# A change to a kernel

A Trainium2 kernel in raw Bass. Each change is traced through the code before it is run; then its result is given, and at the end why.

## The inputs

From the reference program:

~~~python
D_MODEL = 1024
BATCH = 1
SEQ = 512
DEPTH = 2
N_MIXERS = 2
N_HGRN_LAYERS = (DEPTH + 1) // 2
N_ATTN_LAYERS = DEPTH // 2
HGRN_EXPAND = 128
HGRN_HEADS = D_MODEL // HGRN_EXPAND
HGRN_KEY_DIM = HGRN_EXPAND
HGRN_VAL_DIM = D_MODEL // HGRN_HEADS
HGRN_QK_WIDTH = HGRN_HEADS * HGRN_KEY_DIM
HGRN_V_WIDTH = HGRN_HEADS * HGRN_VAL_DIM
HGRN_IN_WIDTH = 2 * HGRN_QK_WIDTH + 2 * HGRN_V_WIDTH
HGRN_CHUNK = 64
ATTN_HEAD_DIM = 128
DILATED_GROUPS = ((128, 1), (512, 4), (2048, 16))
HEADS_PER_GROUP = 4
N_GROUPS = len(DILATED_GROUPS)
ATTN_HEADS = HEADS_PER_GROUP * N_GROUPS
ATTN_WIDTH = ATTN_HEADS * ATTN_HEAD_DIM
ROPE_THETA = 10000.0
D_FF = ((8 * D_MODEL // 3 + 255) // 256) * 256
NORM_EPS = 1e-6
DEPTH_2 = 1
D_RNN = D_MODEL
RG_HEADS = 4
RG_BLOCK = D_RNN // RG_HEADS
RG_C = 8.0
CONV4_WIDTH = 4
D_CONV = D_MODEL
CONV3_WIDTH = 3
D_FF_2 = ((8 * D_MODEL + 3 * 256 - 1) // (3 * 256)) * 256
PLE_DIM = 256
EPS = 1e-6
W_IN = sum(IN_SPLITS)
_drawn_inputs = setup_inputs
def setup_inputs(seed=0):
    out = dict(first_inputs(seed))
    for name, value in second_inputs(seed + 1).items():
        if name != "x":
            out[name + "_2"] = value
    return out
def setup_inputs(seed=0):
    import zlib
    import numpy as np
    out = dict(_drawn_inputs(seed))
    spreads = {}
    factors = {'hgrn_out_norm': 3.08,
     'b_rg_r_2': 61.482,
     'b_rg_i_2': 32.893,
     'g_ple_2': 7.301,
     'norm_ffn': 3.586,
     'attn_w_qkv': 3.229,
     'attn_w_out': 3.226}
    for name, (base, spread) in spreads.items():
        noise = np.random.default_rng([zlib.crc32(name.encode()), seed]).standard_normal(out[name].shape)
        drawn = base * np.exp(spread * noise) if base else spread * noise
        out[name] = __import__('jax').numpy.asarray(drawn.astype(out[name].dtype))
    for name, factor in factors.items():
        out[name] = (out[name] * factor).astype(out[name].dtype)
    return out
~~~

## The kernel

This version passes the check below. Parts that the changes do not touch are left out, as marked.

~~~python
from contextlib import ExitStack
import numpy as np
import concourse.bass as bass
from concourse import mybir
F32 = mybir.dt.float32
F32R = mybir.dt.float32r
U8 = mybir.dt.uint8
ALU = mybir.AluOpType
ACT = mybir.ActivationFunctionType
AX_X = mybir.AxisListType.X
P = 128
S = 512
DM = 1024
KC = DM // P
DFF = 2816
FT = DFF // P
TT = S // P
HG = 8
AH = 12
GH = 4
# ... lines 21 to 26 stand in the diff
MASKED = -1e30
RG_C = 8.0
V_NORM = 0
V_LB = V_NORM + 9 * KC
V_HG = V_LB + 3 * KC
V_C4W = V_HG + 1
# ... lines 33 to 38 left out
def panel_plan():
    at, first = 0, {}
# ... lines 41 to 50 left out
def group_plan():
    at, first = 0, {}
    for name, n in (("f", 4), ("q", 4), ("i", 4), ("g", 4), ("hgrn_out", 4),
# ... lines 54 to 57 left out
                    ("up2", FT), ("down2", 4), ("ple", 4), ("gate", 4)):
        first[name] = at
        at += n
    return first
SQ0 = [KC * m for m in range(5)] + [KC * (m + 1) for m in range(5, 8)]
# ... lines 63 to 68 stand in the diff
STEPS = len(LEVELS) + 1
def mixer_order():
    f, q, i, g = PAN["f"], PAN["q"], PAN["i"], PAN["g"]
    order = [f, q, i, i + 1, i + 2, i + 3]
    for k in range(1, PAIRS):
        order += [f + k, q + k, g + k - 1]
    return order + [g + PAIRS - 1]
MIX = mixer_order()
HOUT = len(MIX)
# ... lines 78 to 83 left out
class Chain:
    def __init__(self, eng, sem):
        self.eng, self.sem, self.base, self.k, self.i, self.per = eng, sem, 0, 0, None, 0
    def now(self):
        return self.base + self.k if self.i is None else self.per * self.i + (self.base + self.k)
    def step(self, ins):
        ins.then_inc(self.sem, 1)
        self.k += 1
    def settle(self):
        self.eng.wait_ge(self.sem, self.now())
# ... lines 94 to 105 left out
def build(nc, wall, x_t, p_t, vecs_d, ident_d, cs_d, lmask_d, amask_d, sel_d, out_t):
    with ExitStack() as ctx:
        UNIT = 4 * S
        def sb(name, shape, dt=F32):
            return ctx.enter_context(nc.sbuf_tensor(name, shape, dt))
        def sem(name):
            return ctx.enter_context(nc.semaphore(name))
        h = sb("h", [P, KC, S])
        raw = sb("raw", [P, 2, PANEL])
# ... lines 115 to 121 stand in the diff
        ssq2 = sb("ssq2", [P, S])
# ... lines 123 to 129 stand in the diff
        lb = sb("lb", [P, 6, KC])
        spl = sb("spl", [P, 6, KC])
        lmask = sb("lmask", [P, len(LEVELS) + 1, P], U8)
        amask = sb("amask", [P, 4, P])
        region["sel"] = (nc.sbuf_base + 31) // 32 * 32
        sel = sb("sel", [P, GH, P])
        mst = sb("mst", [P, AH, TT])
# ... lines 137 to 144 left out
        def place(name, where, unit, shape, dt=F32):
            return nc.alloc_sbuf_tensor_at(name, shape, dt, offset=region[where] + int(unit * UNIT))
# ... lines 147 to 155 left out
        key = [place(f"key{e}", "a", 20 + 2 * e, [P, 2 * S]) for e in range(2)]
        decay = [place(f"decay{e}", "a", 24 + 2 * e, [P, 2 * S]) for e in range(2)]
        val = place("val", "a", 28, [P, TT, DM])
        gate = place("gate", "a", 36, [P, 4, S])
        scores_of_pair = [place(f"score_pair{e}", "a", 40 + 2 * e, [P, 2 * S]) for e in range(2)]
# ... lines 161 to 184 left out
        asq = place("asq", "a", 40, [P, 2, S])
        gel = place("gel", "a", 42, [P, 2, S])
# ... lines 187 to 192 stand in the diff
        MS = PB[4]
        def pair(g):
            return PB[2 * (g % 2)], PB[2 * (g % 2) + 1]
        def token_bank(n_th, t):
            return PB[6 + t] if n_th == 0 and t < 2 else PB[(2, 3, 6, 7)[t]] if n_th == 2 else PB[t]
# ... lines 198 to 211 left out
        dve_chain = sem("dve_chain")
        masks_ready = sem("masks_ready")
# ... lines 214 to 219 stand in the diff
        rstd_ready = sem("rstd_ready")
        gains_joined = sem("gains_joined")
# ... lines 222 to 236 left out
        gate_ready = sem("gate_ready")
# ... lines 238 to 246 left out
        lev_free = sem("lev_free")
# ... lines 248 to 251 left out
        ket_ready = sem("ket_ready")
        kv_done = sem("kv_done")
# ... lines 254 to 259 stand in the diff
        oh_ready = sem("oh_ready")
        rot_ready = sem("rot_ready")
# ... lines 262 to 315 left out
        def vec(first, j):
            return vecs[:, first + j:first + j + 1]
        def vec_i(first, i, step, s):
            return vecs[:, bass.ds(i * step + (first + s), 1)]
        def span_of(l):
            return 1 << (l - 1)
        def decay_at(p, l):
# ... lines 323 to 325 left out
            at = 2 * S - 4 * S // m
            return decay[p % 2][:, at:at + 2 * S // m]
        def halves_of(t, l):
            m = span_of(l)
            b = t.rearrange("p (n c) -> p n c", c=2 * m)
            return b[:, :, 0:m], b[:, :, m:2 * m]
# ... lines 332 to 338 left out
        def level_bank(l):
            return PB[5 + l % 2]
        def ends_of(p, l):
            t = decay_at(p, l).rearrange("p (n two) -> p n two", two=2)
            to = [P, S // span_of(l), span_of(l)]
            return t[:, :, 0:1].to_broadcast(to), t[:, :, 1:2].to_broadcast(to)
        def tail_bank(hd):
            return PB[5] if hd == HG - 1 else PB[7]
        def root_bank(hd):
            return PB[6] if hd == HG - 1 else MS
        def key_bank(hd):
            return PB[hd - 1] if hd >= HG - 2 else tail_bank(hd)
        def root_of(hd):
            return rstd if hd == HG - 1 else rstd2
# ... lines 353 to 399 left out
        def _(sp):
# ... lines 401 to 424 left out
            sp.dma_start(ident[:], ident_d).then_inc(const_loaded, 16)
# ... lines 426 to 438 left out
            sp.dma_start(un[:], p_t.rearrange("(k p) s -> p k s", p=P)).then_inc(p_loaded, 16)
            load_panels(PAN["down2"] + 4, PAN["ple"])
            for p in range(PAN["ple"], PAN["end"]):
                at = PAN["end"] - 1 if p == PAN["ple"] else p - 1
                sp.wait_ge(lo_ready, p - 1)
                sp.dma_start(raw[:, p % 2, :], wall[at]).then_inc(raw_loaded[p % 2], 16)
# ... lines 445 to 454 left out
        def _(pool):
# ... lines 456 to 470 left out
            def lo_piece(p, a, b):
                s = p % 2
                if a == 0:
                    pool.wait_ge(hi_ready, p + 1)
                for k in range(a, b):
                    c = slice(k * S, (k + 1) * S)
                    ins = nc.gpsimd.tensor_tensor(w_lo[:, s, c], raw[:, s, c], w_hi[:, s, c].bitcast(F32), ALU.subtract)
                if b == 4:
                    ins.then_inc(lo_ready, 1)
# ... lines 480 to 488 left out
            def fold_keys(p, l):
                pool.wait_ge(lev_done, 2 * STEPS * p + 2 * l + 2)
                if l > 1:
                    pool.wait_ge(decay_made, (STEPS - 1) * p + l - 1)
                low = halves_of(key[p % 2], l)[0]
                nc.gpsimd.tensor_tensor(low, low, ends_of(p, l)[1], ALU.mult).then_inc(kend_ready, 1)
            nc.gpsimd.memset(ones[:], 1.0).then_inc(consts_ready, 1)
# ... lines 496 to 504 left out
            pool.wait_ge(sum_added, 6)
            lo_piece(1, 0, 4)
            lo_piece(2, 0, 4)
            lo_piece(3, 0, 4)
            decays(0)
            for n in range(4, 6):
# ... lines 511 to 521 stand in the diff
                    lo_piece(8 + 3 * p, 2, 4)
                    fold_keys(p, 5)
                    decays(p + 1)
                    fold_keys(p, 6)
# ... lines 526 to 533 stand in the diff
                pool.wait_ge(rstd_out, t + 1)
                pool.wait_ge(h_ready, KC * 7 + 10)
                for j in range(OUT_SPLIT, KC):
# ... lines 537 to 539 left out
        def _(act):
            ch = Chain(act, act_chain)
            def af(out, in_, func, **k):
                return nc.scalar.activation(out, in_, func, **k)
            def conv(p, i=None, step=2):
# ... lines 545 to 549 left out
                else:
                    act.wait_ge(raw_loaded[s], i * (8 * step) + 16 * (p // 2 + s))
                    act.wait_ge(panel_done, i * step + (p - 1))
                af(w_hi[:, s, :], raw[:, s, :], ACT.Copy).then_inc(hi_ready, 1)
            def squares(m, j):
# ... lines 555 to 557 left out
                for a in range(2 if m == TWIN else 1):
                    n = SQ0[m] + (2 * j + a if m == TWIN else j)
                    if n >= 2:
                        act.wait_ge(sum_added, n - 1)
                    k = {"scale": vec(GAIN[m], j)} if a else {}
                    af(sq[:, n % 2, :], h[:, j, :], ACT.Square, **k).then_inc(sq_ready, 1)
            def gain_of(m, j):
                return vec(GAIN[m] + (KC if m == TWIN else 0), j)
            def upper(m, j):
                if m == 0:
                    if j:
                        act.wait_ge(x_loaded[j // 2], 16)
                else:
                    act.wait_ge(h_ready, KC * (m - 1 if m <= TWIN else m) + j + 1)
# ... lines 572 to 577 stand in the diff
                    ch.link(af(rstd2[:], MS[:], ACT.Ln, bias=eps[:, 0:1], scale=1.0 / DM))
                    af(rstd2[:], rstd2[:], ACT.Exp, scale=-0.5).then_inc(r4_ready, 1)
                    act.wait_ge(t5_ready, 1)
                    ch.link(af(rstd[:], sq[:, 0, :], ACT.Ln, bias=eps[:, 0:1], scale=1.0 / DM))
                    af(rstd[:], rstd[:], ACT.Exp, scale=-0.5).then_inc(r5_ready, 1)
                    return
                ch.step(af(rstd[:], MS[:], ACT.Ln, bias=eps[:, 0:1], scale=1.0 / DM))
# ... lines 585 to 587 left out
                af(rstd[:], rstd[:], ACT.Exp, scale=-0.5).then_inc(rstd_ready, 1)
# ... lines 589 to 596 left out
            def residual(p0, per, m, ahead=False):
                for q in range(4):
# ... lines 599 to 602 left out
                    for j in (2 * q, 2 * q + 1):
                        upper(m, j)
                    if not (ahead and q < 2):
# ... lines 606 to 611 stand in the diff
                    if s == 0:
                        norm_scale(m)
                    act.wait_ge(sgin_ready, FT * f + s + 1)
                    af(sq[:, s, :], sq[:, s, :], ACT.Silu).then_inc(sg_ready, 1)
                with act.Fori(0, FT // 2 - 1) as i:
                    for s in range(2):
                        conv(PAN[f"up{f}"] + s + 4, i)
                        act.wait_ge(sgin_ready, i * 2 + (FT * f + s + 3))
                        af(sq[:, s, :], sq[:, s, :], ACT.Silu).then_inc(sg_ready, 1)
# ... lines 621 to 623 left out
            def first_upper(n):
                a, b = FIRST_CUTS[n], FIRST_CUTS[n + 1]
                act.wait_ge(first_loaded[n], 16)
                af(w_hi[:, 0, a * HALF:b * HALF], raw[:, 0, a * HALF:b * HALF], ACT.Copy).then_inc(first_hi, 1)
# ... lines 628 to 641 left out
            af(lb[:, 0:3, :], lb[:, 0:3, :], ACT.Exp).then_inc(lb_exp, 1)
            af(spl[:, 1, :], spl[:, 1, :], ACT.Exp).then_inc(lam_exp, 1)
# ... lines 644 to 651 left out
            def gates(p):
                act.wait_ge(gin_ready, p + 1)
                t = gate[:, 2 * p % 4:2 * p % 4 + 2, :]
                af(t, t, ACT.Silu).then_inc(gate_ready, 1)
# ... lines 656 to 670 left out
            def keys_by_token(hd):
                act.wait_ge(ket_done, hd + 1)
                if hd:
                    act.wait_ge(kv_done, hd if hd < HG - 1 else hd - 1)
                af(keys_turned(hd), key_bank(hd)[:, 0:3 * P].rearrange("p (c d) -> p c d", d=P), ACT.Copy)\
                    .then_inc(ket_ready, 1)
            def head_squares(hd):
                act.wait_ge(o_done, hd + 1)
# ... lines 679 to 692 stand in the diff
            def tail(hd, step):
                if step == 0:
                    keys_by_token(hd)
                elif step == 2:
                    head_squares(hd)
                elif step == 3:
                    root(hd)
            for p in range(PAIRS):
                if p:
                    conv(7 + 3 * p)
# ... lines 703 to 709 stand in the diff
                        sigmoids(p + 1)
                    if p < PAIRS - 1 and l == 5:
                        conv(9 + 3 * p)
                        queries(p + 1)
            keys_by_token(HG - 2)
            keys_by_token(HG - 1)
# ... lines 716 to 725 left out
            def exps(hd):
                act.wait_ge(max_ready, hd + 1)
                r = 4 * (hd % 2)
                for n in range(TT):
# ... lines 730 to 732 left out
                    if hd < GH and n:
                        ins = af(s_ab[1][:, n, :], s_ab[1][:, n, :], ACT.Exp, bias=cols[:, r + 1, n:n + 1],
                                 scale=ATT_SCALE, accum_out=cols[:, r + 3, n:n + 1])
# ... lines 736 to 742 left out
            def halves(g, t):
                for c in range(2):
                    bank = qk_banks(g, t)[c]
                    act.wait_ge(qk_ready, 4 * g + t)
                    af(rot[0:64, c, :], bank[64:128, :], ACT.Copy)
                    af(rot[64:128, c, :], bank[0:64, :], ACT.Copy).then_inc(rot_ready, 1)
# ... lines 749 to 766 left out
            def weighted_upper(hd):
                act.wait_ge(prod_ready, hd + 1)
                af(ao_hi[:, hd, :], factor_bank(hd)[:], ACT.Copy).then_inc(aohi_ready, 1)
# ... lines 770 to 806 left out
            af(erow[:], erow[:], ACT.Exp, scale=ATT_SCALE).then_inc(row_exp, 1)
# ... lines 808 to 813 left out
            for g in range(3):
                act.wait_ge(fac_made, g + 1)
                af(fac[0:GH, g, :], erow[:, g, :], ACT.Copy).then_inc(fac_upper, 1)
# ... lines 817 to 837 left out
            for t in range(4):
                for c in range(2):
                    j = 2 * t + c
                    act.wait_ge(rx_scaled, j + 1)
                    af(x4[:, j, :], rx_banks(t)[c][:], ACT.Identity, scale=vec(V_C4W + 3 * KC, j),
                       bias=vec(V_C4B, j)).then_inc(rx_tapped, 1)
                if t < 3:
                    conv(PAN["rx"] + t + 3)
                for j in (2 * t, 2 * t + 1):
                    act.wait_ge(x4_made, j + 1)
                    af(x4_hi[:, j, :], x4[:, j, :], ACT.Copy).then_inc(x4_upper, 1)
# ... lines 849 to 852 left out
            for s in range(2):
                for q in range(4):
# ... lines 855 to 858 left out
                    for c in range(2):
# ... lines 860 to 862 left out
                        else:
                            if j >= 2:
                                act.wait_ge(xi_ready, j - 1)
                            af(un[:, c, :], rg_banks(q)[c][:], ACT.Sigmoid, bias=vec(V_BI, j)).then_inc(ig_ready, 1)
# ... lines 867 to 878 left out
            for j in range(KC):
# ... lines 880 to 882 left out
                af(sq[:, s, :], rr[:, j, :], ACT.Tanh, scale=spl[:, 0, j:j + 1]).then_inc(decay_ready, 1)
                af(asq[:, s, :], rr[:, j, :], ACT.Exp, scale=spl[:, 5, j:j + 1]).then_inc(decay_ready, 1)
                af(rr[:, j, :], rr[:, j, :], ACT.Exp, scale=spl[:, 4, j:j + 1]).then_inc(decay_ready, 1)
                conv(PAN["bg"] + j + 2)
                act.wait_ge(bin_ready, j + 1)
                af(un[:, s, :], un[:, s, :], ACT.Tanh, scale=0.5).then_inc(sgc_ready, 1)
# ... lines 889 to 893 left out
            for j in range(KC):
# ... lines 895 to 898 left out
                af(sq[:, s, :], sq[:, s, :], ACT.Gelu_apprx_tanh).then_inc(gel_ready, 1)
                af(un[:, s, :], un[:, s, :], ACT.Tanh, scale=0.5).then_inc(gel_ready, 1)
# ... lines 901 to 903 left out
                af(m_hi[:, j, :], un[:, s, :], ACT.Copy, scale=0.5).then_inc(mhi_ready, 1)
# ... lines 905 to 919 left out
            for q in range(3):
                if q < 2:
                    conv(PAN["gate"] + q + 2)
                for c in range(2):
                    j = 2 * q + c
                    act.wait_ge(pin_ready, j + 1)
                    af(sgate[:, j, :], sgate[:, j, :], ACT.Tanh, scale=0.5).then_inc(sgate_ready, 1)
# ... lines 927 to 929 left out
            def part_gate(t, c):
                act.wait_ge(pin_ready, 6 + 2 * t + c + 1)
                x = sgate[:, 6 + c, tokens(t)]
                af(x, x, ACT.Tanh, scale=0.5).then_inc(sgate_ready, 1)
# ... lines 934 to 939 left out
            def last_factor(t):
                af(sum_bank(t)[:, tokens(t)], rstd[:, tokens(t)], ACT.Exp, scale=-0.5).then_inc(rstd_ready, 1)
            def last_factor_out(t):
                act.wait_ge(rstd_ready, 8 + t)
                af(rstd[:, tokens(t)], rstd[:, tokens(t)], ACT.Exp, scale=-0.5).then_inc(rstd_out, 1)
# ... lines 945 to 963 left out
        def _(dve):
            ch = Chain(dve, dve_chain)
            tt, ts, stt = nc.vector.tensor_tensor, nc.vector.tensor_scalar, nc.vector.scalar_tensor_tensor
            cp = nc.vector.tensor_copy
            def lower(m, j):
                dve.wait_ge(uhi_ready, KC * m + j + 1)
                stt(u_lo[:, j, :], h[:, j, :], vec(GAIN[m] + (KC if m == TWIN else 0), j), u_hi[:, j, :].bitcast(F32),
                    ALU.mult, ALU.subtract).then_inc(u_ready, 1)
            def sums(m, j):
                for a in range(2 if m == TWIN else 1):
# ... lines 974 to 978 left out
                    else:
                        dve.wait_ge(sum_added, n)
                        ins = tt(total[:], total[:], sq[:, n % 2, :], ALU.add)
                    ins.then_inc(sum_added, 1)
            def residual(p0, g0, per, r, m):
                for q in range(4):
# ... lines 985 to 989 left out
                    dve.sem_inc(group_free, 1)
                    for c in range(2):
# ... lines 992 to 997 stand in the diff
                dve.wait_ge(ready, before + 2)
                dve.sem_inc(group_free, 1)
            def ffn(f, r, m):
                dve.wait_ge(rstd_ready, m + 1)
                with dve.Fori(0, FT // 2) as i:
                    ch.enter(i, 4)
                    for s in range(2):
                        g = GRP[f"up{f}"] + s
                        dve.wait_ge(panel_done, i * 2 + (PAN[f"up{f}"] + s + 1))
                        tt(sq[:, s, :], pair(g)[0][:], rstd[:], ALU.mult).then_inc(sgin_ready, 1)
                        tt(un[:, s, :], pair(g)[1][:], rstd[:], ALU.mult).then_inc(group_free, 1)
# ... lines 1009 to 1012 left out
                        tt(act_lo[:, i * 2 + s, :], un[:, s, :], act_hi[:, i * 2 + s, :].bitcast(F32),
                           ALU.subtract).then_inc(act_ready, 1)
                ch.leave(FT // 2)
                if f == 2:
                    dve.wait_ge(p_loaded, 16)
                    ch.link(cp(p_hi[:], un[:]))
                    tt(p_lo[:], un[:], p_hi[:].bitcast(F32), ALU.subtract).then_inc(pf_ready, 1)
# ... lines 1020 to 1036 left out
            tt(twin, vecs[:, GAIN[TWIN]:GAIN[TWIN] + KC], twin, ALU.mult).then_inc(gains_joined, 1)
# ... lines 1038 to 1062 left out
            def keys(p):
# ... lines 1064 to 1066 left out
                ts(key[p % 2][:], forget[:], -1.0, 1.0, ALU.mult, ALU.add).then_inc(key_ready, 1)
# ... lines 1068 to 1072 left out
            def first_decay(p):
                dve.wait_ge(query_ready, p + 1)
                if p > 1:
                    dve.wait_ge(o_done, 2 * p - 2)
# ... lines 1077 to 1084 left out
            def gate_in(p):
                n = at_g(p)
                dve.wait_ge(panel_done, n + 1)
                both_scaled(n, gate[:, 2 * p % 4:2 * p % 4 + 2, :].rearrange("p c s -> p (c s)"), gin_ready, p)
            def take_products(p, a):
                n = 2 * STEPS * p + a
# ... lines 1091 to 1098 stand in the diff
                dve.wait_ge(lev_free, n)
                bank = level_bank(l)[:].rearrange("p (a n c) -> p a n c", a=2 * TT, c=span_of(l))
                nc.vector.copy_predicated(later_half(scores_of_pair[p % 2][:], l), level_mask(l), bank)\
                    .then_inc(lev_free, 2)
            def chunk_states(hd):
                bank, to = tail_bank(hd), states_of(hd)
# ... lines 1105 to 1107 left out
                if hd:
                    dve.wait_ge(o_done, hd if hd < HG - 1 else hd - 1)
                ch.link(cp(to[:, 0, :], bank[:, 0:P]))
                for c in range(1, 3):
                    ins = stt(to[:, c, :], to[:, c - 1, :], ends[:, c:c + 1], bank[:, c * P:(c + 1) * P],
                              ALU.mult, ALU.add)
# ... lines 1114 to 1126 stand in the diff
                tt(o_lo[:, hd, :], out, o_hi[:, hd, :].bitcast(F32), ALU.subtract).then_inc(oh_ready, 1)
# ... lines 1128 to 1135 stand in the diff
            keys(0)
            first_decay(0)
# ... lines 1138 to 1147 left out
            ch.link(stt(spl[:, 0, :], spl[:, 3, :], 2.0, spl[:, 0, :], ALU.mult, ALU.add))
            ch.link(ts(spl[:, 0, :], spl[:, 0, :], RG_C, None, ALU.mult))
            ts(spl[:, 4, :], spl[:, 0, :], -1.0, None, ALU.mult)
# ... lines 1151 to 1172 stand in the diff
                        elif l == 3:
                            forgets(p + 1)
                        elif l == 5:
                            keys(p + 1)
                            query_in(p + 1)
                        elif l == 7:
# ... lines 1179 to 1191 stand in the diff
                for c in range(2):
                    j = (t // 2) * AH + GH * g + 2 * (t % 2) + c
                    dve.wait_ge(rot_ready, 2 * (4 * g + t) + c + 1)
                    bank = qk_banks(g, t)[c][:]
                    ch.step(tt(bank, bank, cs[:, 0, :], ALU.mult))
# ... lines 1197 to 1206 left out
            def maxima(hd):
# ... lines 1208 to 1210 left out
                bank = score_bank(hd)[:].rearrange("p (n c) -> p n c", c=P)
# ... lines 1212 to 1284 left out
            def weighted(hd):
                dve.wait_ge(fac_done, hd + 1)
                dve.wait_ge(oraw_ready, hd + 1)
                bank = factor_bank(hd)[:]
                tt(bank, o_raw[:, hd, :], bank, ALU.mult).then_inc(prod_ready, 1)
# ... lines 1290 to 1301 left out
            tt(sq[:, 0, :], sq[:, 0, :], PB[5][:], ALU.mult).then_inc(t5_ready, 1)
# ... lines 1303 to 1328 left out
            def x4_lower(t):
                for j in (2 * t, 2 * t + 1):
                    dve.wait_ge(x4_upper, j + 1)
                    tt(x4_lo[:, j, :], x4[:, j, :], x4_hi[:, j, :].bitcast(F32), ALU.subtract).then_inc(x4_ready, 1)
# ... lines 1333 to 1339 left out
            for j in range(KC):
# ... lines 1341 to 1344 left out
                stt(h[:, j, :], h[:, j, :], vec(GAIN[TWIN], j), rstd2[:], ALU.mult, ALU.mult).then_inc(h_ready, 1)
# ... lines 1346 to 1351 left out
            for j in range(KC):
                dve.wait_ge(ig_ready, j + 1)
                tt(x4[:, j, :], x4[:, j, :], un[:, j % 2, :], ALU.mult).then_inc(xi_ready, 1)
# ... lines 1355 to 1361 left out
            for j in range(KC):
                s, g = j % 2, GRP["bg"] + j
                dve.wait_ge(decay_ready, 3 * j + 3)
                stt(m2[:, j, :], asq[:, s, :], 1.0, sq[:, s, :], ALU.add, ALU.mult).then_inc(m2_ready, 1)
                dve.wait_ge(panel_done, PAN["bg"] + j + 1)
                tt(un[:, s, :], pair(g)[1][:], rstd[:], ALU.mult).then_inc(bin_ready, 1)
# ... lines 1368 to 1374 left out
            for j in range(KC):
                s, g = j % 2, GRP["yg"] + j
                dve.wait_ge(panel_done, PAN["yg"] + j + 1)
                tt(sq[:, s, :], pair(g)[0][:], rstd[:], ALU.mult).then_inc(yin_ready, 1)
                tt(un[:, s, :], pair(g)[1][:], rstd[:], ALU.mult).then_inc(yin_ready, 1)
# ... lines 1380 to 1386 left out
                tt(un[:, s, :], un[:, s, :], cc[:, j, :], ALU.add).then_inc(merged_ready, 1)
# ... lines 1388 to 1393 left out
            def gated(j, n, cut):
# ... lines 1395 to 1397 left out
                stt(h[:, j, cut], x, 0.5, h[:, j, cut], ALU.mult, ALU.add).then_inc(h_ready, 1)
            def last_gain(j, n, cut):
                dve.wait_ge(sq_ready, SQ0[7] + n + 1)
                ts(h[:, j, cut], h[:, j, cut], vec(GAIN[7], j), None, ALU.mult).then_inc(gained, 1)
            dve.wait_ge(rstd_ready, 7)
            for q in range(3):
                g = GRP["gate"] + q
                dve.wait_ge(panel_done, PAN["gate"] + q + 1)
# ... lines 1406 to 1408 left out
                if q == 0:
                    dve.wait_ge(group_free, GRP["gate"] + 2)
# ... lines 1411 to 1413 left out
                for j in (2 * q, 2 * q + 1):
                    dve.wait_ge(sq_ready, SQ0[7] + j + 1)
                    if j == 0:
                        ins = cp(ssq[:], sq8[:, j, :])
                    else:
                        dve.wait_ge(sum_added, SQ0[7] + j)
                        ins = tt(ssq[:], ssq[:], sq8[:, j, :], ALU.add)
                    ins.then_inc(sum_added, 1)
# ... lines 1422 to 1451 left out
        def _(pe):
            def mm(out, lhsT, rhs, start=True, stop=True):
                return nc.tensor.matmul(out, lhsT, rhs, start=start, stop=stop, skip_group_check=True)
            def at(c, i, step):
                return c if i is None else i * step + c
            def panel(p, g, x_hi, x_lo, i=None, pstep=2, gstep=2, ks=tuple(range(KC)), first=True, last=True,
# ... lines 1458 to 1461 left out
                pe.wait_ge(hi_ready, at(p + 1, i, pstep))
                if first and free:
                    pe.wait_ge(*free)
                elif first:
                    pe.wait_ge(group_free, at(g + 1, i, gstep))
# ... lines 1467 to 1482 left out
                pe.wait_ge(lo_ready, at(p + 1, i, pstep))
# ... lines 1484 to 1493 left out
            def first_panel():
                w = [t[:, 0, :].rearrange("p (k c) -> p k c", c=HALF) for t in (w_hi, w_lo)]
                pe.wait_ge(group_free, 1)
                for k in range(KC):
                    if k in FIRST_CUTS:
                        pe.wait_ge(first_hi, FIRST_CUTS.index(k) + 1)
# ... lines 1500 to 1528 left out
            def by_tokens(p0, g, n_th, tile_of, beside=None):
                for s in range(2):
# ... lines 1531 to 1534 left out
                    for t in range(TT):
# ... lines 1536 to 1539 left out
                        for n in range(4):
                            k = 4 * s + n
                            for a, (x, v) in enumerate(((u_hi, w[0]), (u_lo, w[0]), (u_hi, w[1]))):
                                ins = mm(token_bank(n_th, t)[:], tile_of(x[:, k, :], t), v[:, n, :], k == 0 and a == 0,
                                         k == KC - 1 and a == 2)
                        if t == TT - 1:
                            ins.then_inc(panel_done, 1)
                        elif s:
                            ins.then_inc(tok_done, 1)
# ... lines 1549 to 1558 stand in the diff
                ins.then_inc(ms_ready, 1)
            def token_columns():
                pe.wait_ge(rstd_ready, 3)
                for k in range(2 * TT):
                    bank, tile_of = ((PB[5], near), (MS, far))[k // TT]
                    ins = nc.tensor.transpose(near(bank, k % TT), tile_of(rstd, k % TT), ident[:])
                ins.then_inc(columns_done, 1)
            def last_sum(t):
                pe.wait_ge(sum_added, SQ0[7] + 6)
                mm(sum_bank(t)[:, tokens(t)], ones[:], ssq[:, tokens(t)], True, False)
                for c in range(2):
                    pe.wait_ge(sq_ready, SQ0[7] + 6 + 2 * t + c + 1)
# ... lines 1571 to 1595 left out
            def near(t, n):
                return t[:, n * P:(n + 1) * P]
            def far(t, n):
                return t[:, n::TT]
            def ffn(f, m):
                project(f"up{f}", FT, u_hi, u_lo, m)
# ... lines 1602 to 1609 stand in the diff
                by_tokens(2 + 2 * t, 2 + 2 * t, t, near)
            def k_step(n, k, x_hi, x_lo):
                w = [t[:, n % 2, :].rearrange("p (k c) -> p k c", c=HALF) for t in (w_hi, w_lo)]
# ... lines 1613 to 1615 left out
                for c in range(2):
                    for a, (v, x) in enumerate(((w[0], x_hi), (w[0], x_lo), (w[1], x_hi))):
                        ins = mm(pair(n)[c][:], v[:, k, c * P:(c + 1) * P], x[:, k, :], k == 0 and a == 0,
                                 k == KC - 1 and a == 2)
                if k == KC - 1:
                    ins.then_inc(panel_done, 1)
# ... lines 1622 to 1627 stand in the diff
                if a == 0 and l == 0:
                    pe.wait_ge(query_ready, p + 1)
                    pe.wait_ge(key_ready, p + 1)
                elif a == 0:
# ... lines 1632 to 1634 left out
                if a == 0:
                    if l == 0 and p or l == 1:
                        pe.wait_ge(lev_free, 2 * STEPS * p + 2 * l)
                    elif l > 2:
# ... lines 1639 to 1648 stand in the diff
                if hd >= HG - 2:
                    pe.wait_ge(lev_free, 2 * STEPS * PAIRS - 2 * (HG - 1 - hd))
                elif hd:
                    pe.wait_ge(on_ready, hd)
                for c in range(TT - 1):
                    ins = nc.tensor.transpose(near(key_bank(hd), c), near(key[hd // 2 % 2], TT * (hd % 2) + c), ident[:])
                ins.then_inc(ket_done, 1)
            def chunk_states(hd):
                pe.wait_ge(ket_ready, hd + 1)
                if hd == HG - 2:
                    pe.wait_ge(on_ready, hd)
# ... lines 1660 to 1662 left out
            def outputs(hd):
                pe.wait_ge(states_ready, hd + 1)
                pe.wait_ge(qdec_ready, STEPS * (hd // 2 + 1))
                pe.wait_ge(lev_free, 2 * STEPS * (hd // 2 + 1))
                bank = tail_bank(hd)
                for c in range(TT):
                    ins = mm(near(bank, c), near(val[:, c, :], hd), near(scores[hd % 4], c), True, c == 0)
                    if c:
                        ins = mm(near(bank, c), states_of(hd)[:, c - 1, :], near(q_dec[hd // 2 % 2], TT * (hd % 2) + c),
# ... lines 1672 to 1681 stand in the diff
                elif step == 1:
                    chunk_states(hd)
                elif step == 2:
# ... lines 1685 to 1744 left out
            def weigh(hd):
                g, c = hd // GH, (hd % GH) * P
                bank = weigh_bank(hd)
# ... lines 1748 to 1760 left out
            def factor(hd):
# ... lines 1762 to 1766 left out
                mm(factor_bank(hd)[:], sel_r[:, hd % GH, :], fac[:, hd // GH, :]).then_inc(fac_done, 1)
# ... lines 1768 to 1943 left out
def _constants():
# ... lines 1945 to 1950 left out
    lmask = np.stack([*lm, a == b], axis=1).astype(np.float32)
# ... lines 1952 to 1956 left out
    return np.eye(P, dtype=np.float32), cs.astype(np.float32), lmask, amask.astype(np.float32), sel
def kernel(**inputs):
# ... lines 1959 to 1961 left out
    ident, cs, lmask, amask, sel = _constants()
# ... lines 1963 to 1974 left out
~~~

## The check

Each version is built for the chip and then run in the instruction-level simulator with its race detector on. The run must end, and the outputs must be finite and agree with the reference within bounds. A version can fail by a data race, a semaphore race, a deadlock, NaN or inf, wrong values, a read of memory that it has not written, or a refusal by the build. The simulator fills memory that was never written with NaN and refuses most reads of bytes that still belong to an earlier tile.

## Change 1, to the kernel above

~~~diff
--- before.py
+++ after.py
@@ -21,6 +21,8 @@
 PLE = 256
 PANEL = 2048
 HALF = PANEL // KC
+LEAST_BLOCK = 16
+CUT = 32
 LEVELS = (64, 32, 16, 8, 4, 2, 1)
 EPS = 1e-6
 ATT_SCALE = 128 ** -0.5
@@ -63,6 +65,9 @@
 GAIN = [V_NORM + KC * m for m in range(5)] + [V_NORM + KC * (m + 1) for m in range(5, 8)]
 TWIN = 4
 OUT_SPLIT = 6
+SPLIT_HEADS = 4
+def splits_before(m):
+    return m - 1 + (m > TWIN)
 PAN = panel_plan()
 GRP = group_plan()
 PAIRS = HG // 2
@@ -115,7 +120,7 @@
         w_hi = sb("w_hi", [P, 2, PANEL], F32R)
         w_lo = sb("w_lo", [P, 2, PANEL], F32R)
         sq = sb("sq", [P, 2, S])
-        region = {"un": (nc.sbuf_base + 31) // 32 * 32}
+        region = {"un": (nc.sbuf_base + 31) // 32 * 32, "sq": (nc.sbuf_base + 31) // 32 * 32 - 2 * UNIT}
         un = sb("un", [P, 2, S])
         ssq = sb("ssq", [P, S])
         region["ssq2"] = (nc.sbuf_base + 31) // 32 * 32
@@ -123,7 +128,8 @@
         rstd2 = sb("rstd2", [P, S])
         rstd = sb("rstd", [P, S])
         rcol = sb("rcol", [P, 2 * TT])
-        ones = sb("ones", [P, P])
+        ones_r = sb("ones_r", [P, P], F32R)
+        ones = ones_r[:].bitcast(F32)
         ident = sb("ident", [P, P])
         vecs = sb("vecs", [P, V_ALL])
         eps = sb("eps", [P, 1])
@@ -187,6 +193,8 @@
         side = place("side", "a", 0, [P, KC, S])
         sgate = place("sgate", "a", 8, [P, KC, S])
         sq8 = place("sq8", "a", 16, [P, KC, S])
+        sum_hi = [place(f"sum_hi{a}", where, 0, [P, S], F32R) for a, where in enumerate(("sq", "un"))]
+        sum_lo = [place(f"sum_lo{a}", where, 1, [P, S], F32R) for a, where in enumerate(("sq", "un"))]
         p_hi = place("p_hi", "ssq2", 0, [P, 2, S], F32R)
         p_lo = place("p_lo", "un", 0, [P, 2, S], F32R)
         PB = [ctx.enter_context(nc.psum_tensor(f"bank{i}", [P, S], F32)) for i in range(8)]
@@ -214,6 +222,8 @@
         h_ready = sem("h_ready")
         sq_ready = sem("sq_ready")
         sum_added = sem("sum_added")
+        sum_upper = sem("sum_upper")
+        sum_split = sem("sum_split")
         ms_ready = sem("ms_ready")
         columns_done = sem("columns_done")
         columns_scaled = sem("columns_scaled")
@@ -254,6 +264,8 @@
         states_ready = sem("states_ready")
         o_done = sem("o_done")
         osq_ready = sem("osq_ready")
+        osq_upper = sem("osq_upper")
+        osq_split = sem("osq_split")
         oms_done = sem("oms_done")
         orstd_ready = sem("orstd_ready")
         on_ready = sem("on_ready")
@@ -511,11 +523,11 @@
                 lo_piece(n, 0, 4)
             for p in range(PAIRS):
                 lo_piece(6 + 3 * p, 0, 4) if p == 0 else lo_piece(6 + 3 * p, 2, 4)
-                lo_piece(7 + 3 * p, 0, 2)
-                fold_keys(p, 1)
-                lo_piece(7 + 3 * p, 2, 4)
-                fold_keys(p, 2)
                 if p < PAIRS - 1:
+                    lo_piece(7 + 3 * p, 0, 2)
+                    fold_keys(p, 1)
+                    lo_piece(7 + 3 * p, 2, 4)
+                    fold_keys(p, 2)
                     fold_keys(p, 3)
                     lo_piece(8 + 3 * p, 0, 2)
                     fold_keys(p, 4)
@@ -526,8 +538,13 @@
                     lo_piece(9 + 3 * p, 0, 2)
                     fold_keys(p, 7)
                 else:
+                    fold_keys(p, 1)
+                    fold_keys(p, 2)
                     for l in range(3, STEPS):
                         fold_keys(p, l)
+                        if l != 6:
+                            k = (3, 4, 5, 7).index(l)
+                            lo_piece(HOUT, k, k + 1)
             lo_panels(HOUT + 1, PAN["end"])
             for t in range(2):
                 pool.wait_ge(gained, OUT_SPLIT + 2 * (t + 1))
@@ -572,6 +589,10 @@
                 if m == TWIN and j == 0:
                     act.wait_ge(gains_joined, 1)
                 af(u_hi[:, j, :], h[:, j, :], ACT.Copy, scale=gain_of(m, j)).then_inc(uhi_ready, 1)
+            def upper_sums(m):
+                for a in range(2 if m == TWIN else 1):
+                    act.wait_ge(sum_added, SQ0[m] + (2 * KC - 1 + a if m == TWIN else KC))
+                    af(sum_hi[a][:], (ssq2 if a else ssq)[:], ACT.Copy).then_inc(sum_upper, 1)
             def norm_scale(m):
                 act.wait_ge(ms_ready, m + 1)
                 if m == TWIN:
@@ -606,6 +627,8 @@
                         conv(p0 + per * (q + 1) + 1)
                     for j in (2 * q, 2 * q + 1):
                         squares(m, j)
+                if m < 6:
+                    upper_sums(m)
             def ffn(f, m):
                 for s in range(2):
                     conv(PAN[f"up{f}"] + s + 2)
@@ -679,14 +702,19 @@
                 if hd > 1:
                     act.wait_ge(oms_done, hd - 1)
                 af(sq[:, hd % 2, :], tail_bank(hd)[:], ACT.Square).then_inc(osq_ready, 1)
+                if hd < SPLIT_HEADS:
+                    act.wait_ge(osq_ready, hd + 1)
+                    if hd:
+                        act.wait_ge(oms_done, hd)
+                    af(sum_hi[1][:], sq[:, hd % 2, :], ACT.Copy).then_inc(osq_upper, 1)
             def root_log(hd):
                 act.wait_ge(oms_done, hd + 1)
                 if 0 < hd < HG - 1:
-                    act.wait_ge(on_ready, hd)
+                    act.wait_ge(orstd_ready, hd)
                 ch.step(af(root_of(hd)[:], root_bank(hd)[:], ACT.Ln, bias=eps[:, 0:1], scale=1.0 / P))
             def root_exp(hd):
                 ch.settle()
-                af(root_of(hd)[:], root_of(hd)[:], ACT.Exp, scale=-0.5).then_inc(orstd_ready, 1)
+                af(root_bank(hd)[:], root_of(hd)[:], ACT.Exp, scale=-0.5).then_inc(orstd_ready, 1)
             def root(hd):
                 root_log(hd)
                 root_exp(hd)
@@ -703,7 +731,7 @@
                 for l in range(STEPS):
                     if p:
                         tail(2 * p - 2 + l // 4, l % 4)
-                        if l == (1 if p < PAIRS - 1 else 2):
+                        if l == 1:
                             gates(p - 1)
                     if p < PAIRS - 1 and l == 2:
                         conv(8 + 3 * p)
@@ -992,6 +1020,12 @@
                         lower(m, 2 * q + c)
                     for c in range(2):
                         sums(m, 2 * q + c)
+                for a in range(0 if m == 6 else 2 if m == TWIN else 1):
+                    dve.wait_ge(sum_upper, splits_before(m) + a + 1)
+                    if m == TWIN:
+                        dve.wait_ge(sum_added, SQ0[m] + 2 * KC)
+                    tt(sum_lo[a][:], (ssq2 if a else ssq)[:], sum_hi[a][:].bitcast(F32), ALU.subtract)\
+                        .then_inc(sum_split, 1)
             def scaled_pair(g, tiles, ready, before):
                 for c in range(2):
                     tt(tiles[c], pair(g)[c][:], rstd[:], ALU.mult).then_inc(ready, 1)
@@ -1091,8 +1125,8 @@
                 dve.wait_ge(lev_done, n + 1)
                 bank = PB[5 + a][:].rearrange("p (n c) -> p n c", c=P)
                 s3 = scores[(2 * p + a) % 4][:].rearrange("p (n c) -> p n c", c=P)
-                tt(s3, bank, ident[:].rearrange("p (n c) -> p n c", n=1).to_broadcast([P, TT, P]), ALU.mult)\
-                    .then_inc(lev_free, 1)
+                own = lmask[:, len(LEVELS):len(LEVELS) + 1, :].to_broadcast([P, TT, P])
+                nc.vector.copy_predicated(s3, own, bank).then_inc(lev_free, 1)
             def take_level(p, l):
                 n = 2 * STEPS * p + 2 * l
                 dve.wait_ge(lev_done, n + 2)
@@ -1114,13 +1148,17 @@
                     if c == 1:
                         ch.link(ins)
                 ins.then_inc(states_ready, 1)
-            def head_scaled(hd):
+            def head_lower(hd):
+                dve.wait_ge(osq_upper, hd + 1)
+                tt(sum_lo[1][:], sq[:, hd % 2, :], sum_hi[1][:].bitcast(F32), ALU.subtract).then_inc(osq_split, 1)
+            def head_taken(hd):
+                dve.wait_ge(osq_ready, hd + 1)
+                dve.wait_ge(gate_ready, hd // 2 + 1)
+                t = gate[:, hd % 4, :]
+                stt(t, tail_bank(hd)[:], vec(V_HG, 0), t, ALU.mult, ALU.mult).then_inc(on_ready, 1)
+            def head_normed(hd):
+                dve.wait_ge(on_ready, hd + 1)
                 dve.wait_ge(orstd_ready, hd + 1)
-                stt(root_bank(hd)[:], tail_bank(hd)[:], vec(V_HG, 0), root_of(hd)[:], ALU.mult, ALU.mult)\
-                    .then_inc(on_ready, 1)
-            def head_gated(hd):
-                dve.wait_ge(on_ready, hd + 1)
-                dve.wait_ge(gate_ready, hd // 2 + 1)
                 out = root_bank(hd)[:]
                 ch.link(tt(out, out, gate[:, hd % 4, :], ALU.mult))
                 ch.link(cp(o_hi[:, hd, :], out))
@@ -1128,8 +1166,8 @@
             def tail(hd, step):
                 if step == 1:
                     chunk_states(hd)
-                elif step == 3:
-                    head_scaled(hd)
+                elif step == 2:
+                    head_taken(hd)
             forget_in(0)
             query_in(0)
             forgets(0)
@@ -1151,22 +1189,28 @@
             ts(spl[:, 5, :], spl[:, 0, :], -2.0, None, ALU.mult)
             dve.wait_ge(const_loaded, 80)
             cp(lmask[:], lmask_f[:]).then_inc(masks_ready, 1)
+            dve.wait_ge(masks_ready, 1)
+            for e in range(2):
+                ins = nc.vector.memset(scores_of_pair[e][:], 0.0)
+            ch.step(ins)
             cp(sel_r[:], sel[:]).then_inc(sel_ready, 1)
-            dve.wait_ge(masks_ready, 1)
+            ch.settle()
             for p in range(PAIRS):
                 for l in range(STEPS):
                     if l == 0:
                         take_products(p, 0)
                         take_products(p, 1)
                     else:
+                        if 0 < p < PAIRS - 1 and l % 4 == 3:
+                            head_lower(2 * p - 2 + l // 4)
                         fold_queries(p, l)
                         take_level(p, l)
-                    if p and l == (1 if p < PAIRS - 1 else 2):
+                    if p and l == 1:
                         gate_in(p - 1)
                     if l == 4 and p:
-                        head_gated(2 * p - 2)
+                        head_normed(2 * p - 2)
                     if l == 0 and p > 1:
-                        head_gated(2 * p - 3)
+                        head_normed(2 * p - 3)
                     if p < PAIRS - 1:
                         if l == 2:
                             forget_in(p + 1)
@@ -1179,13 +1223,14 @@
                             first_decay(p + 1)
                     if p:
                         tail(2 * p - 2 + l // 4, l % 4)
-            head_gated(HG - 3)
+            head_normed(HG - 3)
+            gate_in(PAIRS - 1)
             chunk_states(HG - 2)
             chunk_states(HG - 1)
-            gate_in(PAIRS - 1)
-            for hd in (HG - 2, HG - 1):
-                head_scaled(hd)
-                head_gated(hd)
+            head_taken(HG - 2)
+            head_taken(HG - 1)
+            head_normed(HG - 2)
+            head_normed(HG - 1)
             residual(PAN["hgrn_out"], GRP["hgrn_out"], 1, 0, 1)
             ffn(0, 1, 1)
             def rotate(g, t):
@@ -1549,10 +1594,14 @@
                         if beside:
                             beside(s, t)
             def norm(m):
-                pe.wait_ge(sum_added, SQ0[m] + (2 * KC if m == TWIN else KC))
-                ins = mm(MS[:], ones[:], ssq[:])
-                if m == TWIN:
-                    ins = mm(PB[5][:], ones[:], ssq2[:])
+                if 0 < m < 6:
+                    for a, bank in enumerate((MS, PB[5]) if m == TWIN else (MS,)):
+                        pe.wait_ge(sum_split, splits_before(m) + a + 1)
+                        mm(bank[:], ones_r[:], sum_hi[a][:], True, False)
+                        ins = mm(bank[:], ones_r[:], sum_lo[a][:], False, True)
+                else:
+                    pe.wait_ge(sum_added, SQ0[m] + KC)
+                    ins = mm(MS[:], ones[:], ssq[:])
                 if m == 0:
                     for t in range(TT):
                         ins = mm(PB[5][:, t:t + 1], near(ssq, t), ones[:, 0:1])
@@ -1602,8 +1651,8 @@
                 residual(f"down{f}", act_hi, act_lo, (0, 8, 16, FT), (act_ready, FT * f))
             pe.sem_inc(group_free, 2)
             pe.wait_ge(consts_ready, 1)
-            for _ in range(17):
-                ins = mm(PB[7][:, 0:P], ones[:], ones[:])
+            for n in range(17):
+                ins = mm(near(PB[5], n % TT), ones[:], ones[:])
             first_panel()
             panel(1, 1, u_hi, u_lo, m=0, norm_at=KC)
             for t in range(2):
@@ -1622,6 +1671,9 @@
             def out_step(n, k):
                 pe.wait_ge(oh_ready, k + 1)
                 k_step(n, k, o_hi, o_lo)
+            def early_late(bank, k, q, m, b, col):
+                early, late = slice(2 * m * b, 2 * m * b + m), slice(2 * m * b + m, 2 * m * (b + 1))
+                return mm(bank[early, col + m * b:col + m * (b + 1)], k[:, early], q[:, late])
             def level(p, l, a):
                 n = 2 * STEPS * p + 2 * l + a
                 q = query if l == 0 else q_dec[p % 2]
@@ -1639,10 +1691,18 @@
                         pe.wait_ge(lev_free, 2 * STEPS * p + 2 * l - 2)
                 for c in range(TT * a, TT * a + TT):
                     if l == 0:
-                        ins = mm(near(PB[5 + a], c - TT * a), near(key[p % 2], c), near(q, c))
+                        for b in range(P // CUT):
+                            at = slice(CUT * b, CUT * (b + 1))
+                            ins = mm(near(PB[5 + a], c - TT * a)[at, at], near(key[p % 2], c)[:, at], near(q, c)[:, at])
+                    elif span_of(l) >= LEAST_BLOCK:
+                        for b in range(P // (2 * span_of(l))):
+                            ins = early_late(near(level_bank(l), c // 2), near(key[p % 2], c), near(q, c),
+                                             span_of(l), b, (c % 2) * P // 2)
                     else:
-                        ins = mm(level_bank(l)[:, c * P // 2:(c + 1) * P // 2], near(key[p % 2], c),
-                                 halves_of(near(q, c), l)[1])
+                        for b in range(P // CUT):
+                            at, to = slice(CUT * b, CUT * (b + 1)), c * P // 2 + b * CUT // 2
+                            ins = mm(level_bank(l)[at, to:to + CUT // 2], near(key[p % 2], c)[:, at],
+                                     halves_of(near(q, c)[:, at], l)[1])
                 ins.then_inc(lev_done, 1)
             def keys_by_token(hd):
                 pe.wait_ge(kend_ready, (STEPS - 1) * (hd // 2 + 1))
@@ -1672,10 +1732,15 @@
                                  False, True)
                 ins.then_inc(o_done, 1)
             def mean_squares(hd):
-                pe.wait_ge(osq_ready, hd + 1)
                 if 0 < hd < HG - 1:
                     pe.wait_ge(oh_ready, hd)
-                mm(root_bank(hd)[:], ones[:], sq[:, hd % 2, :]).then_inc(oms_done, 1)
+                if hd < SPLIT_HEADS:
+                    pe.wait_ge(osq_split, hd + 1)
+                    mm(root_bank(hd)[:], ones_r[:], sum_hi[1][:], True, False)
+                    mm(root_bank(hd)[:], ones_r[:], sum_lo[1][:], False, True).then_inc(oms_done, 1)
+                else:
+                    pe.wait_ge(osq_ready, hd + 1)
+                    mm(root_bank(hd)[:], ones[:], sq[:, hd % 2, :]).then_inc(oms_done, 1)
             def tail(hd, step):
                 if step == 0:
                     keys_by_token(hd)
~~~

### Trace

1. Hunks, in order.
   - Constants LEAST_BLOCK, CUT, SPLIT_HEADS; `splits_before`.
   - A "sq" region; `ones` becomes a F32 view of `ones_r`.
   - `sum_hi`/`sum_lo` over sq and un.
   - New semaphores sum_upper, sum_split, osq_upper, osq_split.
   - Pool: w_lo of panel HOUT cut into four pieces in the last pair.
   - ACT: `upper_sums`; a split copy in `head_squares`; `root_log` waits orstd_ready; `root_exp` writes root_bank; `gates` at l==1.
   - DVE: `sum_lo`; `take_products` by predicated copy; `head_lower`/`head_taken`/`head_normed`; memset of scores; tail order.
   - PE: `norm` and `mean_squares` in F32R; warm-up into PB[5]; `level` in blocks.

2. Placement. sq is [P,2,S], 4096 bytes, and UNIT is 2048, so `- 2 * UNIT` from the base after sq is sq's start. sum_hi[0]/sum_lo[0] are sq[:,0]/sq[:,1]; index 1 gives the halves of un. No space is added.

3. Split counts. `splits_before` gives 0,1,2,3,5 for m=1..5. TWIN (m=4) uses counts 4 and 5, m=5 uses 6. ACT has `if m < 6`, DVE skips m==6, and PE has `0 < m < 6`. `last_gain` uses SQ0[7], so m=7 has its own path. The counts agree.

4. Does sum_hi[0] overwrite a square still being read? For m=1, ACT waits sum_added SQ0[1]+8, so both sq slots are consumed. For TWIN, SQ0=32. ACT a=0 waits 32+15=47, the add of n=46, the last in slot 0; n=47 lives in slot 1. sum_lo[0] covers slot 1, and DVE first waits `SQ0[m] + 2 * KC` = 48. ssq2 is complete at a=1's wait of 48. Closed. The next writer of sq in ffn waits rstd_ready, which follows the norm matmuls.

5. Is un free at TWIN? Its last printed reader is DVE in the ffn loop. act_ready, PE, panel_done and sum_added then lead to ACT. The normalisation consumes ms_ready before un is reused. Closed on the printed lines.

6. Are the F32R operands legal? sum_hi is written by a F32R copy and sum_lo by a F32R subtract. ones_r is filled by `nc.gpsimd.memset(ones[:], 1.0)` through the F32 view. 1.0 is exact, so values hold. Whether the builder insists on a F32R-typed writer the Trainium skill does not say; `sel_r` is filled by a F32R copy, so a small risk stays. Start/stop flags are True,False then False,True: one group, correct.

7. Level blocks. For l=0, four 32x32 diagonal blocks; the mask is a==b, so each needed element lies inside. For m=8, pairs of 16 fit in a 32 cut; columns are c*64+16b, 16 wide, and `halves_of` on 32 columns gives 16. For m=16, rows start at 32b and columns at c*64+16b; c=5 gives near slice 2 plus 64, that is 320. For m=64, rows 0..63, 64 columns. Output partitions start at 0, 32, 64 or 96, positions the Trainium skill's tensor page allows. Each matmul is a complete group, so clearing neighbours' written bits leaves their data, as its PSUM page states.

8. Does DVE read PSUM never written, since `copy_predicated` still takes whole banks? PB[5]: the 17 warm-up products cover `n % TT` = 0..3, all 512 columns. PB[6]: by_tokens with n_th=0, t=0 writes 512 columns on 128 partitions. Both precede the levels on PE. Closed.

9. The off-diagonal part of scores was zeroed by the multiply with ident. It is now zeroed once by memset over both pair tiles. Later writes hit only the diagonal and level masks, the same positions for each pair, so zeros persist. `own` is index 7 of eight, the a==b entry. masks_ready is waited before the memset and `ch.settle()` before the first take. The level copy waits lev_free n=16p+2 at l=1, so it follows both products.

10. Split heads. head_lower runs at p=1 (l=3: head 0, l=7: head 1) and p=2 (heads 2, 3), exactly hd<4. For head 1, ACT squares at l=6 after o_done 2, waits oms_done 1, writes sum_hi[1]; DVE at l=7 waits osq_upper 2; PE waits osq_split 2. sum_lo[1] is protected by the same oms_done. No cycle: DVE's source is one step earlier, and PE's osq_split comes from `head_lower`, which stands ahead of DVE's other waits of that step. Whether another mixer tile is placed over un lies in the omitted placement lines.

11. Tail bank. head_taken waits osq_ready, so ACT and DVE do not read PB[7] together, and on_ready now covers both reads. keys_by_token(1) at l=4 waits on_ready 1, made at l=2. gate_ready 1 comes from l=1. head_taken has one PSUM tensor, head_normed likewise.

12. Root bank. ACT settles Ln before Exp writes MS; head_normed waits orstd_ready; the next mean_squares waits oh_ready, after o_lo read the bank. For head 7 the root is PB[6] and rstd. gate_in(3), which reads rstd, now precedes chunk_states, hence precedes root_log(7). Gate slots are rewritten only after their head_normed: slots 0,1 at p=3 l=1, heads 0,1 finished by p=2 l=0.

13. Could the later lo_ready of HOUT deadlock? Pieces 0..3 follow folds 3, 4, 5, 7; the increment comes after lev_done of level 7, pair 3. That hangs only if PE uses HOUT before that level. Likewise gate_in(3) ahead of chunk_states needs panel 15 issued before outputs(6). PE's main loop is left out. Panel 15's w_lo is finished at the head of Pool's pair 3, the place f has in earlier pairs, so early issue fits. No printed line shows a cycle.

14. Weighing. No fault follows from the printed lines. The riskiest new access is the whole-bank read over partial blocks, closed by the warm-up into `near(PB[5], n % TT)` and the token matmuls. Residual risks are the PE order of HOUT, hidden tiles over un, and the F32-typed write of ones_r. The forecast is a pass.

Verdict before the run: it passes the check (chance of passing: 70 in 100).

### Result

The version passed the check. It also gave the right result on a Trainium2 chip.

## Why change 1 passed

A near version failed with a data race:

~~~text
PsumBankConflict: PSUM bank conflict (core 0): DVE READ(bank7) and the earlier Activation READ(bank7) both use PSUM bank 7, partitions 0-31, and nothing orders them: the earlier instruction is Activation instruction #51 and engine DVE is only synchronized with Activation instructions through #50.
Prior Instruction I-638 : ACT Activation wait:S[o_done]>=1 out=[dt.float32@sq_set:[[1024, 128], [1, 512]]] in=[dt.float32@bank7_set:[[512, 128], [1, 512]], 0, 1, 0] func=ActivationFunctionType.Square  update:S[osq_ready]++1
[cut]
~~~

From that version to this one:

~~~diff
--- before.py
+++ after.py
@@ -1153,5 +1153,5 @@
                 tt(sum_lo[1][:], sq[:, hd % 2, :], sum_hi[1][:].bitcast(F32), ALU.subtract).then_inc(osq_split, 1)
             def head_taken(hd):
-                dve.wait_ge(o_done, hd + 1)
+                dve.wait_ge(osq_ready, hd + 1)
                 dve.wait_ge(gate_ready, hd // 2 + 1)
                 t = gate[:, hd % 4, :]
~~~

The place where it could most easily break is bank 7, which `tail_bank(hd)` returns for every head but the last. After change 1 two engines read that bank for the same head: ACT squares it in `af(sq[:, hd % 2, :], tail_bank(hd)[:], ACT.Square).then_inc(osq_ready, 1)`, and DVE scales it in `head_taken`. Before the change, `head_scaled` waited `orstd_ready`, which comes after the square through the mean-square matmul and the root, so the two reads were far apart.

The line that keeps it right is `dve.wait_ge(osq_ready, hd + 1)`: the square's own completion raises that semaphore.

The near version waited `o_done` there, which only says that PE has finished the bank. The ACT square waits for the same event, so both reads became ready together. The message names that pair: a DVE read of bank7 against Activation I-638, the `Square` that waits `S[o_done]>=1` and updates `osq_ready`, with DVE synchronised only through the Activation instruction before it.

The rule is in the Trainium skill's PSUM page: two engines on one bank and quadrant at once collide, reads against reads included. The message agrees with it.

The trace in hindsight. The forecast was right. Step 11 decided it: `head_taken waits osq_ready, so ACT and DVE do not read PB[7] together`, exactly the line the near version lacked. Step 14, though, ranked the whole-bank read over partial blocks as riskiest.

Steps 5, 10 and 13 leaned on left-out lines (placement of tiles over un, PE's main loop); step 6 left the F32-view write of `ones_r` open. The result settles that the build accepts that write and that no deadlock or race arises from the hidden order. The chip run, separately, gave the right result.

To carry over. When a change moves a PSUM read earlier, check that its wait is raised by the other engine's reader of that bank, or by something that comes after that read, and not merely by the bank's producer, since two reads by different engines collide too.
